# A change to a kernel

A Trainium2 kernel in Tile. Each change is traced through the code before it is run; then its result is given, and at the end why.

## The inputs

From the reference program:

~~~python
D_MODEL = 2048
BATCH = 1
SEQ = 256
DEPTH = 2
CTX_LEN = 256
GRID_W = 64
CHUNK = 128
EPS = 1e-6
A_HEADS = 4
A_DIM = 128
A_WIDTH = A_HEADS * A_DIM
B_HEADS = 8
B_KV_HEADS = 2
HEAD_DIM = 128
B_GROUP = B_HEADS // B_KV_HEADS
B_WIDTH = B_HEADS * HEAD_DIM
B_KV_WIDTH = B_KV_HEADS * HEAD_DIM
WINDOW = 128
ROPE_THETA = 10000.0
ROPE_FREQS = HEAD_DIM // 4
C_GROUPS = 4
C_DIM = 128
C_WIDTH = C_GROUPS * C_DIM
MIX_WIDTH = A_WIDTH + B_WIDTH + C_WIDTH
SPLIT_SIZES = (A_WIDTH, A_WIDTH, A_WIDTH, B_WIDTH, B_KV_WIDTH, B_KV_WIDTH, B_WIDTH, C_WIDTH, C_WIDTH)
IN_COLS = 3 * A_WIDTH + 2 * B_WIDTH + 2 * B_KV_WIDTH + 2 * C_WIDTH
NEG_INF = -1e30
kernel_name = "hybrid_gmlp_swa_fnet_diffusion_trunk"
_drawn_inputs = setup_inputs
def setup_inputs(seed: int = 0) -> dict:
    key = jax.random.key(seed)
    ks = jax.random.split(key, 20)
    nrm = jax.random.normal
    f32 = jnp.float32
    return {
        "x": nrm(ks[0], (BATCH, SEQ, D_MODEL), f32),
        "c": nrm(ks[1], (BATCH, D_MODEL), f32),
        "ctx": nrm(ks[2], (BATCH, CTX_LEN, D_MODEL), f32),
        "c_ctx": nrm(ks[3], (D_MODEL,), f32),
        "w_mod": nrm(ks[4], (DEPTH, D_MODEL, 3 * D_MODEL), f32) * D_MODEL ** -0.5,
        "b_mod": nrm(ks[5], (DEPTH, 3 * D_MODEL), f32) * 0.01,
        "g_pre": 1.0 + 0.01 * nrm(ks[6], (DEPTH, D_MODEL), f32),
        "g_post": 1.0 + 0.01 * nrm(ks[7], (DEPTH, D_MODEL), f32),
        "w_in": nrm(ks[8], (DEPTH, D_MODEL, IN_COLS), f32) * D_MODEL ** -0.5,
        "w_out": nrm(ks[9], (DEPTH, MIX_WIDTH, D_MODEL), f32) * MIX_WIDTH ** -0.5,
        "g_sgu": 1.0 + 0.01 * nrm(ks[10], (DEPTH, A_WIDTH), f32),
        "w_sgu": nrm(ks[11], (DEPTH, A_HEADS, CHUNK, CHUNK), f32) * CHUNK ** -0.5,
        "b_sgu": nrm(ks[12], (DEPTH, A_HEADS, CHUNK), f32) * 0.01,
        "sink": nrm(ks[13], (DEPTH, B_HEADS), f32) * 0.5,
        "w_fourier": nrm(ks[14], (DEPTH, C_GROUPS, C_DIM, C_DIM), f32) * C_DIM ** -0.5,
        "b_fourier": nrm(ks[15], (DEPTH, C_GROUPS, C_DIM), f32) * 0.01,
    }
def setup_inputs(seed=0):
    import zlib
    import numpy as np
    out = dict(_drawn_inputs(seed))
    spreads = {}
    factors = {'b_mod': 3.051,
     'g_pre': 5.301,
     'g_post': 7.411,
     'g_sgu': 8.0,
     'b_sgu': 8.0,
     'sink': 8.0,
     'b_fourier': 8.0}
    for name, (base, spread) in spreads.items():
        noise = np.random.default_rng([zlib.crc32(name.encode()), seed]).standard_normal(out[name].shape)
        drawn = base * np.exp(spread * noise) if base else spread * noise
        out[name] = __import__('jax').numpy.asarray(drawn.astype(out[name].dtype))
    for name, factor in factors.items():
        out[name] = (out[name] * factor).astype(out[name].dtype)
    return out
~~~

## The kernel

This version passes the check below. Parts that the changes do not touch are left out, as marked.

~~~python
from contextlib import ExitStack
import concourse.bass as bass
import concourse.tile as tile
from concourse import mybir
from concourse._compat import with_exitstack
F32 = mybir.dt.float32
F32R = mybir.dt.float32r
BF16 = mybir.dt.bfloat16
AF = mybir.ActivationFunctionType
ALU = mybir.AluOpType
P = 128
D = 2048
KT = D // P
S = 256
T = 2 * S
EPS = 1e-6
SCALE = 128 ** -0.5
NEG = -1e30
ORDER = [0, 1, 2, 3, 12, 13, 14, 15, 4, 5, 6, 7, 8, 9, 10, 11]
PAIRS, ALONE = [0, 2, 4, 6], list(range(8, KT))
COL = dict(au=0, av=512, ag=1024, q=1536, k=2560, v=2816, bg=3072, cx=4096, cg=4608)
def units():
    u = []
    u += [("av", COL["av"], 512, 4 * i, 4) for i in range(4)]
    u += [("au01", COL["au"], 256, 8 * i, 8) for i in range(2)]
    u += [(f"au{h}", COL["au"] + 128 * h, 128, 0, 16) for h in (2, 3)]
    u += [(f"cx{h}", COL["cx"] + 128 * h, 128, 0, 16) for h in range(4)]
    u += [(f"ag{h}", COL["ag"] + 128 * h, 128, 0, 16) for h in range(4)]
    u += [(f"cg{h}", COL["cg"] + 128 * h, 128, 0, 16) for h in range(4)]
    u += [(f"k{h}", COL["k"] + 128 * h, 128, 0, 16) for h in range(2)]
    u += [("v", COL["v"], 256, 8 * i, 8) for i in range(2)]
    u += [(f"q{h}", COL["q"] + 128 * h, 128, 0, 16) for h in range(8)]
    u += [(f"bg{h}", COL["bg"] + 128 * h, 128, 0, 16) for h in range(8)]
    return u
UNITS = units()
UIDX = {}
for _i, _u in enumerate(UNITS):
    UIDX.setdefault(_u[0], []).append(_i)
CONST = [("ident", 128), ("sel", 2), ("selq", 32), ("cos", 256), ("sin", 256), ("cc", 128), ("sc", 128),
# ... lines 40 to 44 left out
NCONST = _o
NFIRST = 162
NKEEP = COFF["m0"][0]
VEC = [("bmod", 48), ("gpre", 16), ("gpost", 16), ("gsgu", 4), ("bf", 4)]
# ... lines 49 to 52 left out
NVEC = _o
@with_exitstack
def trunk_kernel(ctx: ExitStack, tc: tile.TileContext, xT, xhalf, cT, wss, wsl, wmod, win, wout0, wout1, const, vec, rows,
                 wmat, bs, sink, out):
    nc = tc.nc
    V, A, G, PE, DMA = nc.vector, nc.scalar, nc.gpsimd, nc.tensor, nc.sync
    pool = ctx.enter_context(tc.tile_pool(name="sb", bufs=1))
    psum = ctx.enter_context(tc.tile_pool(name="ps", bufs=1, space=bass.MemoryType.PSUM))
    W2K = 7
    cnt = [0]
    def sb(shape, dt, tag, bufs=1):
        cnt[0] += 1
        return pool.tile(shape, dt, tag=tag, bufs=bufs, name=f"{tag}_{cnt[0]}")
    def w2k(shape, dt=F32):
        return sb(shape, dt, "w2k", W2K)
    def mm_ps(name="mm"):
        cnt[0] += 1
        return psum.tile([P, 512], F32, tag="mm", bufs=6, name=f"ps_{name}_{cnt[0]}")
    def ms_ps(name="ms"):
        cnt[0] += 1
        return psum.tile([P, 512], F32, tag="ms", bufs=2, name=f"ps_{name}_{cnt[0]}")
    ct = sb([P, KT, 2], F32, "ct")
    DMA.dma_start(ct, cT)
    vecs = sb([P, 2, NVEC], F32, "vecs")
    DMA.dma_start(vecs, vec)
    cst = sb([P, NKEEP - P], F32, "cst")
    ones = sb([P, P], F32, "ones")
    V.memset(ones, 1.0)
    mhalf = sb([P, 4], F32, "mhalf")
    V.memset(mhalf, -0.5)
    zero4 = sb([P, 4], F32, "zero4")
    V.memset(zero4, 0.0)
    cs = sb([P, KT, 2], F32, "cs")
    A.activation(cs, ct, AF.Silu)
    cpad = sb([P, KT, 32], F32, "kt0")
    V.memset(cpad, 0.0)
    V.tensor_copy(cpad[:, :, 0:2], cs)
    class low:
        def __init__(self, n):
            self.n = n
        def __enter__(self):
            self.p = tc.cur_priority
            tc.cur_priority = self.p + self.n
        def __exit__(self, *a):
            tc.cur_priority = self.p
    def cc(name):
        o, w = COFF[name]
        return cst[:, o - P:o - P + w]
    def vc(l, name):
        o, w = VOFF[name]
        return vecs[:, l, o:o + w]
    identr = sb([P, P], F32R, "identr")
    ident = identr.bitcast(F32)
# ... lines 106 to 109 left out
    def mod_cols(l, cb, ps8):
# ... lines 111 to 115 left out
        else:
            dst = (gs[l] if what == 1 else gg0)[:, sl]
            g = vc(l, "gpre" if what == 1 else "gpost")[:, sl].unsqueeze(2).to_broadcast([P, 4, 2])
            V.scalar_tensor_tensor(out=dst, in0=ps8, scalar=1.0 if what == 1 else 0.0, in1=b,
                                   op0=ALU.add, op1=ALU.add)
            V.tensor_tensor(out=dst, in0=dst, in1=g, op=ALU.mult)
    def mod_start(k0, nk):
        ps = ms_ps("mod")
        n = 2 * P * nk
        for kg in range(4):
            src = wss[PAIRS.index(k0), kg] if nk == 2 else wsl[ALONE.index(k0), kg]
            if nk == 1:
                tags = (("mraw", "mraw", "macc", "vv"), ("mg", "mgl", "yo0 yo1", "yo2 yo3"))[k0 % 2][kg]
            else:
                tags = " ".join(f"{t}{8 + 2 * kg + i}" for i in range(2) for t in ("hh", "hl"))
            tags = tags.split()
            ws, step = [], 4 // len(tags)
            for kk, tag in zip(range(0, 4, step), tags):
                w = sb([P, step, n], F32, tag, 2 if tag == "mraw" else 1)
                DMA.dma_start(w, src[:, kk:kk + step])
                ws += [w[:, i] for i in range(step)]
            for kk in range(4):
                PE.matmul(ps[32 * kk:32 * kk + 32, 0:n], cpad[:, kg * 4 + kk], ws[kk], start=kg == 0,
                          stop=kg == 3, tile_position=(0, 32 * kk))
            if kg < 3:
                yield
        r = w2k([P, n])
        V.transpose(r, ps[:, 0:n])
        yield
        ps = ms_ps("modc")
        rv = r.rearrange("p (j q c) -> p j q c", q=4, c=32)
        for q in range(4):
            PE.matmul(ps[32 * q:32 * q + 32, 0:4 * nk], cc("selq"), rv[:, :, q, 0:2], start=True, stop=True,
                      tile_position=(0, 32 * q))
        v = ps[:, 0:4 * nk].rearrange("p (j s) -> p j s", s=2)
        sl = slice(k0, k0 + nk)
        bm = vc(0, "bmod")
        def wide(c):
            return c.unsqueeze(2).to_broadcast([P, nk, 2])
        V.scalar_tensor_tensor(out=gs[0][:, sl], in0=v[:, 0:nk], scalar=1.0, in1=wide(bm[:, 16 + k0:16 + k0 + nk]),
                               op0=ALU.add, op1=ALU.add)
        V.tensor_tensor(out=gs[0][:, sl], in0=gs[0][:, sl], in1=wide(vc(0, "gpre")[:, sl]), op=ALU.mult)
        V.tensor_tensor(out=sh[0][:, sl], in0=v[:, nk:2 * nk], in1=wide(bm[:, sl]), op=ALU.add)
    def mod_dve(l, cb, red):
        acc = sb([P, 2, 512], F32, "macc")
        for kg in range(4):
            for kk in range(4):
                if kk % 2 == 0:
                    w = sb([P, 2, 512], F32, "mraw", 2)
# ... lines 165 to 174 left out
        t = sb([P, 2, 512], F32, "mraw", 2)
# ... lines 176 to 186 left out
        ps = ms_ps("modc")
# ... lines 188 to 199 left out
                    w = sb([P, 2, 512], F32, "mraw", 2)
# ... lines 201 to 214 left out
        ps = ms_ps("gate")
        PE.matmul(ps, ones, g1[c], start=True, stop=True)
        V.tensor_tensor(out=g1[c], in0=r[0], in1=ps, op=ALU.add)
        V.tensor_tensor(out=g1[c], in0=g1[c], in1=r[1], op=ALU.mult)
    def mod_rest():
        yield from mod_four(0, range(8, 12))
        yield from mod_four(1, range(4, 8))
        yield from mod_four(1, range(0, 4))
        while "acc" not in state:
            yield
        yield from mod_gate1()
    state = {"ctx": [], "phase": "", "owed": 0.0}
    mods = mod_rest()
    LAG = 400
    YF = [5.0, 2.8], [6.0, 5.2]
    RATE = dict(au0=2, cx0=2.2, ag0=2.2, cg0=2.2, k0=2, v0=2, q0=1.8, bg0=2.2, out0=2.8,
                k1=2.5, v1=2.5, q1=1, bg1=0.3, out1=1.4)
    NEAR = [1] * 6 + [0] * 6 + [1, 2, 3]
    LOWC = 60
    YT = 3.0
    GATES = {4: 0}, {0: 1}, {0: 2, 14: 3}, {}
    YH = 2.0
    NX, LATE = 4, 6
    YX, YR, YC, YE = 1.0, 0.8, 1.5, 5.0
    YQ, YA, YB = [5.5, 6.0], [10.0, 8.0], [3.8, 4.0]
    def pace():
        state["owed"] += RATE.get(state["phase"], 0.0) / 2
        while state["owed"] >= 1:
            state["owed"] -= 1
            with low(LAG), tc.issue_after(W.last.ins):
                next(mods, None)
    class Later:
        def __init__(self):
            self.now, self.tasks = 0.0, []
        def add(self, gen, delay=0.0):
            self.tasks.append([self.now + delay, gen])
        def step(self, t):
            d = next(t[1], None)
            if d is None:
                self.tasks.remove(t)
            else:
                t[0] = max(t[0], self.now) + d
        def tick(self, dt):
            self.now += dt
            for t in list(self.tasks):
                if t[0] <= self.now:
                    self.step(t)
        def flush(self):
            while self.tasks:
                self.step(min(self.tasks, key=lambda t: t[0]))
    later = Later()
    HELD = 3
    NHI, NLO, NRAW = 4, 4, 3
    TAIL = [(("mraw", 2), ("mraw", 2)), (("macc", 1), ("ws bsb", 1)),
            (("yo8 yo9", 1), ("yo10 yo11", 1)), (("yo12 yo13", 1), ("yo14 yo15", 1))]
    BACK = 8
    class Stream:
        AHEAD = 3
        def __init__(self):
            self.src, self.out, self.pos, self.stop = [], [], 0, 0
            self.place, self.behind = {}, {}
            for l in range(2):
                def half(name, i, h):
                    return win[l, UIDX[name][i], h]
                for i in range(2):
                    self.src += [half("av", 2 * i, 0), half("au01", i, 0), half("av", 2 * i, 1),
                                 half("av", 2 * i + 1, 0), half("au01", i, 1), half("av", 2 * i + 1, 1)]
                for i, u in enumerate(UNITS):
                    if u[0] not in ("av", "au01"):
                        self.src += [win[l, i, 0], win[l, i, 1]]
                if l == 0:
                    self.src += [wout0[j, i] for j in range(KT) for i in range(2)]
                else:
                    self.src += [wout1[c, i] for c in range(4) for i in range(8)]
                if l == 0:
                    n = len(self.src) - 2 * HELD
                    self.place[n] = (("mraw", 2), ("mraw", 2))
                    self.place[n + 1] = (("macc", 1), ("mg", 1))
            for i, tags in enumerate(TAIL):
                self.place[len(self.src) - len(TAIL) + i] = tags
        def emit(self):
            tags = self.place.get(len(self.out), (("whi", NHI), ("wlo", NLO)))
            r = sb([P, 1024], F32, "raw", NRAW)
            DMA.dma_start(r, self.src[len(self.out)])
            hi, lo = ([sb([P, 1024 // len(t[0].split())], F32R, tag, t[1]) for tag in t[0].split()] for t in tags)
            with ExitStack() as after:
                for i in self.behind.get(len(self.out), ()):
                    after.enter_context(tc.issue_after(i.ins))
                n = 1024 // max(len(hi), len(lo))
                for i in range(0, 1024, n):
                    c = slice(i, i + n)
                    ph, pl = part((hi, lo), c)
                    A.copy(ph, r[:, c])
                    self.last = V.tensor_tensor(out=pl, in0=r[:, c], in1=ph.bitcast(F32), op=ALU.subtract)
            self.out.append((hi, lo))
        def fetch(self):
            while len(self.out) < min(self.pos + 1 + (NEAR[self.pos] if self.pos < len(NEAR) else self.AHEAD), self.stop or len(self.src)):
                self.emit()
        def next(self):
            self.fetch()
            pace()
            self.pos += 1
            return self.out[self.pos - 1]
    W = Stream()
    def mm3(ps, st, mv, start, stop):
        PE.matmul(ps, st[0], mv[0], start=start, stop=False)
        PE.matmul(ps, st[0], mv[1], start=False, stop=False)
        PE.matmul(ps, st[1], mv[0], start=False, stop=stop)
    def part(w, c):
        def of(t):
            if not isinstance(t, list):
                return t[:, c]
            n = t[0].shape[-1]
            return t[c.start // n][:, c.start % n:c.start % n + c.stop - c.start]
        return of(w[0]), of(w[1])
    split = {}
    def split_into(hi, lo, src):
        A.copy(hi, src)
        V.tensor_tensor(out=lo, in0=src, in1=hi.bitcast(F32), op=ALU.subtract)
        return hi, lo
    def split_of(src, tag):
        n = src.shape[-1]
        return split_into(sb([P, n], F32R, tag + "h"), sb([P, n], F32R, tag + "l"), src)
    def rstd_cols(sums, n, dim):
        t = sb([P, 4], F32, "rs_a", 2)
        V.tensor_scalar(out=t[:, :n], in0=sums, scalar1=1.0 / dim, scalar2=EPS, op0=ALU.mult, op1=ALU.add)
        r = sb([P, 4], F32, "rs_b", 2)
        G.tensor_tensor(out=r[:, :n], in0=t[:, :n], in1=mhalf[:, :n], op=ALU.pow)
        return r
    def rstd_diag(sums, n, dim):
        r = rstd_cols(sums, n, dim)
        dg = w2k([P, n, P])
        for j in range(n):
            V.tensor_scalar(out=dg[:, j], in0=ident, scalar1=r[:, j:j + 1], scalar2=None, op0=ALU.mult)
        return dg
    def col_sums(ps, q, n, start=True, stop=True):
        if start:
            PE.matmul(ps[:, 0:n], ones, zero4[:, 0:n], start=True, stop=False)
        for j in range(n):
            PE.matmul(ps[:, j:j + 1], q[:, j * P:(j + 1) * P], ones[:, 0:1], start=False, stop=stop and j == n - 1)
    def bcast(dg, n):
        ps = ms_ps("rb")
        PE.matmul(ps[:, 0:n * P], ones, dg.rearrange("p a b -> p (a b)"), start=True, stop=True)
        return ps
    yo = [None] * KT
    hh = [None] * KT
    hl = [None] * KT
    def new_h(k):
        hh[k] = sb([P, T], F32R, f"hh{k}")
        hl[k] = sb([P, T], F32R, f"hl{k}")
    def h_of(l, k, sl):
        if l == 0:
            return hh[k][:, sl], hl[k][:, sl]
        s, a = sl.start // S, sl.start % S
        t, b = (hh, hl)[s][k], a + sl.stop - sl.start
        return t[:, a:b], t[:, S + a:S + b]
    def make_h(l, k, rb, streams):
        t = w2k([P, T])
        for s in streams:
            sl = slice(s * S, (s + 1) * S)
            rsl = slice((s - streams[0]) * S, (s - streams[0] + 1) * S)
            V.scalar_tensor_tensor(out=t[:, sl], in0=yo[k][:, sl], scalar=gs[l][:, k, s:s + 1],
                                   in1=rb[:, rsl], op0=ALU.mult, op1=ALU.mult)
        for s in streams:
            sl = slice(s * S, (s + 1) * S)
            first = A.activation(h_of(l, k, sl)[0], t[:, sl], AF.Identity, bias=sh[l][:, k, s:s + 1])
        for s in streams:
            sl = slice(s * S, (s + 1) * S)
            hi, lo = h_of(l, k, sl)
            last = V.scalar_tensor_tensor(out=lo, in0=t[:, sl], scalar=sh[l][:, k, s:s + 1],
                                          in1=hi.bitcast(F32), op0=ALU.add, op1=ALU.subtract)
        return first, last
    def add_sq(acc, src, sl, first):
        if first:
            A.activation(acc[:, sl], src, AF.Square)
        else:
            q = w2k([P, T])
            A.activation(q[:, sl], src, AF.Square)
            V.tensor_tensor(out=acc[:, sl], in0=acc[:, sl], in1=q[:, sl], op=ALU.add)
    FULL, LAT, CTX = slice(0, T), slice(0, S), slice(S, T)
    PASS = 0.648 / T
    def tunit(n, sl=None):
        sl = slice(0, n) if sl is None else sl
        ps = mm_ps("t")
        for k in range(KT):
            if k % 8 == 0:
                w = W.next()
            c = slice((k % 8) * P, (k % 8 + 1) * P)
            mm3(ps[:, sl], part(w, c), (hh[k][:, sl], hl[k][:, sl]), k == 0, k == KT - 1)
            later.tick(PASS * n)
        return ps
    def mm2(ps, w, h, k):
        PE.matmul(ps, w[0], h, start=k == 0, stop=False)
        PE.matmul(ps[:, 0:S], w[1], h[:, 0:S], start=False, stop=k == KT - 1)
    def joined(ps):
        t = sb([P, S], F32, "join", 2)
        A.copy(t, ps[:, S:T])
        V.tensor_tensor(out=t, in0=t, in1=ps[:, 0:S], op=ALU.add)
        return t
    def tunit1(streams):
        pss = [mm_ps("t") for _ in streams]
        for k in range(KT):
            if k % 8 == 0:
                w = W.next()
            for s, ps in zip(streams, pss):
                mm2(ps, part(w, slice((k % 8) * P, (k % 8 + 1) * P)), (hh, hl)[s][k], k)
                later.tick(PASS * S)
        return [joined(ps) for ps in pss]
    def hold_unit(ws, sl):
        ps = mm_ps("t")
        for k in range(KT):
            c = slice((k % 8) * P, (k % 8 + 1) * P)
            mm3(ps[:, sl], part(ws[k // 8], c), (hh[k][:, sl], hl[k][:, sl]), k == 0, k == KT - 1)
            later.tick(PASS * (sl.stop - sl.start))
        return ps
    blocks = [(k, 2) for k in PAIRS] + [(k, 1) for k in ALONE]
    def layer(l):
        last = l == 1
        n = S if last else T
        nt = n // P
        ysl = (lambda k: y1[k] if k < 4 else yo[k][:, S:T]) if last else (lambda k: yo[k])
        y1 = {}
        if last:
            a = sb([P, 4, 256], F32, "macc")
            c = [sb([P, 2, S], F32, f"kt{j}") for j in range(2)]
            for j in range(4):
                y1[j], y1[12 + j] = a[:, j], c[j // 2][:, j % 2]
        ytmp = (lambda k: y1.get(k)) if last else ysl
        av = [mm_ps("av") for _ in range(nt)]
        au = [mm_ps("au") for _ in range(2)]
        def start_av(k, ts):
            c = slice((k % 2) * 512, (k % 2 + 1) * 512)
            for t in ts:
                sl = slice(t * P, (t + 1) * P)
                mm3(av[t], h_of(l, k, sl), part(avw, c), k == 0, k == KT - 1)
        def start_au(k):
            for j in range(2):
                c = slice((k % 4) * 256 + j * P, (k % 4) * 256 + (j + 1) * P)
                if last:
                    mm2(au[j], part(auw, c), hh[k], k)
                else:
                    mm3(au[j], part(auw, c), (hh[k], hl[k]), k == 0, k == KT - 1)
            later.tick(PASS * 512 * nt + PASS * n * 2)
        for i, (k0, nk) in enumerate(blocks):
            mod = mod_start(*blocks[i + 1]) if l == 0 and i + 1 < len(blocks) else iter(())
            def step():
                next(mod, None)
            for k in range(k0, k0 + nk):
                made = prep_h(l, k)
            if l == 1 and i == 0:
                W.behind = {len(W.out): made, len(W.out) + 1: made}
                with tc.issue_after(made[0].ins), tc.issue_after(made[1].ins):
                    state["late"]()
            if k0 % 2 == 0:
                avw = W.next()
            if k0 % 4 == 0:
                auw = W.next()
            for _ in range(2 if nk == 2 else 4):
                step()
            start_av(k0, range(nt))
            if nk == 2:
                start_au(k0)
                step()
                step()
                start_av(k0 + 1, range(nt // 2))
            step()
            if nk == 2:
                start_av(k0 + 1, range(nt // 2, nt))
            start_au(k0 + nk - 1)
        if l == 0:
            for k in range(KT):
                yo[k] = sb([P, T], F32, f"yo{k}")
            DMA.dma_start(cst[:, NFIRST - P:], const[:, NFIRST:NKEEP])
            with low(LOWC):
                for name in ("m0", "ct", "nst"):
                    o, w = COFF[name]
                    raw = w2k([P, w])
                    DMA.dma_start(raw, const[:, o:o + w])
                    if w == P:
# ... lines 494 to 501 left out
        bsb = sb([P, 4, P], F32, "bsb")
        DMA.dma_start(bsb, bs[l][None].to_broadcast([P, 4, P]))
        skb = sb([P, 8], F32, "skb")
        DMA.dma_start(skb, sink[l][None].to_broadcast([P, 8]))
        nskb = sb([P, 8], F32, "nskb")
        V.tensor_scalar(out=nskb, in0=skb, scalar1=-1.0, scalar2=None, op0=ALU.mult)
        def branch_a():
            vt = [w2k([P, 512]) for _ in range(nt)]
            ss = sb([P, 4], F32, "ss")
            for j in range(2):
                A.activation(ytmp(j), joined(au[j]) if last else au[j], AF.Gelu_apprx_tanh)
            for t in range(nt):
                A.activation(vt[t], av[t], AF.Gelu_apprx_tanh)
            for t in range(nt):
                A.activation(av[t], vt[t], AF.Square, accum_out=ss[:, t:t + 1])
            r = rstd_cols(ss[:, 0:nt], nt, 512)
            for t in range(nt):
                V.tensor_scalar(out=vt[t], in0=vt[t], scalar1=r[:, t:t + 1], scalar2=None, op0=ALU.mult)
            yield 12.0 if l == 0 else 7.0
            for h in range(4):
                ps = ms_ps("mix")
                for t in range(nt):
                    PE.matmul(ps[:, t * P:(t + 1) * P], vt[t][:, h * P:(h + 1) * P], ws[:, h], start=True, stop=True)
                m = w2k([P, nt, P])
                V.scalar_tensor_tensor(out=m, in0=ps[:, 0:n].rearrange("p (t q) -> p t q", q=P),
                                       scalar=vc(l, "gsgu")[:, h:h + 1],
                                       in1=bsb[:, h].unsqueeze(1).to_broadcast([P, nt, P]),
                                       op0=ALU.mult, op1=ALU.add)
                V.tensor_tensor(out=ytmp(h), in0=ytmp(h), in1=m.rearrange("p t q -> p (t q)"), op=ALU.mult)
                yield (12.0 if h == 1 else 2.0) if l == 0 else (7.0 if h == 1 else 2.0)
        mg = sb([P, 4, 2, P], F32R, "mg"), sb([P, 4, 2, P], F32R, "mgl")
        def fourier_mats():
            for j, nm in enumerate(("cc", "sc")):
                ps = ms_ps("mg")
                PE.matmul(ps, cc(nm), wf.rearrange("p g d -> p (g d)"), start=True, stop=True)
                split_into(mg[0][:, :, j], mg[1][:, :, j], ps.rearrange("p (g d) -> p g d", d=P))
            yield 0.0
        def fourier(g, ps):
            e = w2k([P, n // S, 2, P])
            p2 = ps[:, 0:n].rearrange("p (s t) -> p s t", t=S)
            A.copy(e[:, :, :, 0:1], ps[:, 0:n].rearrange("p (s j t) -> p s j t", j=2, t=P)[:, :, :, 0:1])
# ... lines 543 to 562 left out
            A.activation(ytmp(12 + g), z[:, 0:n], AF.Identity, bias=vc(l, "bf")[:, g:g + 1])
        def rope(hi, lo, ps, ctx=None):
            if ctx is None and hi.shape[-1] > S:
                ctx = ps[:, S:T]
# ... lines 567 to 578 left out
        kt, vv = [], None
        rots, nrot = [], [0]
        def attention(h, ps):
# ... lines 582 to 623 left out
            o, pts = None, []
            def pv(half):
                for j in range(2):
                    kk = 2 * half + j
# ... lines 628 to 647 left out
        def gate(k, ps):
            assert not last or k < 4 or k in state["ctx"]
            th = w2k([P, n])
            A.activation(th, ps[:, 0:n], AF.Tanh, scale=0.5)
            V.scalar_tensor_tensor(out=th, in0=th, scalar=1.0, in1=ps[:, 0:n], op0=ALU.add, op1=ALU.mult)
            V.scalar_tensor_tensor(out=ysl(k), in0=th, scalar=0.5, in1=ysl(k) if 4 <= k < 12 else ytmp(k), op0=ALU.mult, op1=ALU.mult)
        later.add(branch_a())
        later.add(fourier_mats(), 3.0)
        later.tick(0.0)
        state["phase"] = f"au{l}"
        for h in (2, 3):
            ps = tunit1([0])[0] if last else tunit(n)
            A.activation(ytmp(h), ps[:, 0:n], AF.Gelu_apprx_tanh)
        after_start(l)
        state["phase"] = f"cx{l}"
        for g in range(4):
            ps = tunit1([0])[0] if last else tunit(n)
            later.add(fourier(g, ps))
            later.tick(0.0)
# ... lines 667 to 676 left out
        r = sb([P, 4, S], F32, "mgl")
# ... lines 678 to 684 left out
        vv = sb([P, 1024], F32R, "vv"), sb([P, 1024], F32R, "mg")
# ... lines 686 to 707 left out
        src = [ysl(k) for k in range(KT)]
        for i, k in enumerate(ORDER):
            new_h(i)
            A.copy(hh[i][:, 0:n], src[k])
            V.tensor_tensor(out=hl[i][:, 0:n], in0=src[k], in1=hh[i][:, 0:n].bitcast(F32), op=ALU.subtract)
    def o_evac(j, ps, o, acc, streams, first):
        for s in streams:
            sl = slice(s * S, (s + 1) * S)
# ... lines 716 to 718 left out
    def out_proj():
        acc = sb([P, T], F32, "acc")
        state["phase"] = "out0"
        for j in range(KT - HELD):
            ps = tunit(T)
            yo[j] = sb([P, T], F32, f"yo{j}")
            o_evac(j, ps, yo[j], acc, [0, 1], j == 0)
        held = []
        W.stop = len(W.src) // 2
        state["phase"] = ""
        for j in range(KT - HELD, KT):
            held.append([W.next(), W.next()])
            ps = hold_unit(held[-1], LAT)
            yo[j] = sb([P, T], F32, f"yo{j}")
            o_evac(j, ps, yo[j], acc, [0], False)
        later.add(boundary(acc), 1.0)
        for j in range(KT - HELD, KT):
            ps = hold_unit(held[j - KT + HELD], CTX)
            if j < KT - 1:
                with low(200):
                    o_evac(j, ps, yo[j], acc, [1], False)
        state["late"] = lambda: o_evac(KT - 1, ps, yo[KT - 1], acc, [1], False)
        W.stop = 0
        later.flush()
        return acc
    def finish():
# ... lines 745 to 758 left out
        sums = sb([P, 2, 4], F32, "sums")
# ... lines 760 to 765 left out
        def evac(c, t, ps):
# ... lines 767 to 770 left out
            if c == 2:
                V.tensor_reduce(out=tot[:, t:t + 1], in_=sums[:, t, 0:3], axis=mybir.AxisListType.X, op=ALU.add)
                V.tensor_scalar(out=tot[:, t:t + 1], in0=tot[:, t:t + 1], scalar1=1.0 / D, scalar2=EPS,
                                op0=ALU.mult, op1=ALU.add)
        def close(t, ps):
            ms, r = (sb([P, 1], F32, t, 2) for t in ("rs_a", "rs_b"))
            V.tensor_scalar(out=ms, in0=sums[:, t, 3:4], scalar1=1.0 / D, scalar2=tot[:, t:t + 1], op0=ALU.mult,
                            op1=ALU.add)
            G.tensor_tensor(out=r, in0=ms, in1=mhalf[:, 0:1], op=ALU.pow)
            V.tensor_tensor(out=gy[3, t], in0=ps, in1=g1[3], op=ALU.mult)
            for c, i, n in ((0, 0, 256), (0, 256, 256), (1, 0, 512), (3, 0, 512), (2, 0, 512)):
                sl = slice(i, i + n)
                o = gy[c, t][:, sl]
                if c == 3:
                    A.activation(o, o, AF.Copy, scale=r)
                    G.tensor_tensor(out=o, in0=o, in1=x1[c, t], op=ALU.add)
                else:
                    V.scalar_tensor_tensor(out=o, in0=o, scalar=r, in1=x1[c, t][:, sl], op0=ALU.mult, op1=ALU.add)
                DMA.dma_start(out[t * P:(t + 1) * P, c * 512 + i:c * 512 + i + n], o)
        for c in range(4):
# ... lines 791 to 807 left out
            evac(c, 1, pss[1])
        close(1, pss[1])
    rbs = {}
    def rms_of(s, acc, wait):
        ps = ms_ps("rs")
        col_sums(ps, acc, 2)
        dg = rstd_diag(ps[:, 0:2], 2, D)
        yield wait
        return bcast(dg, 2)[:, 0:S]
    def boundary(acc):
        x0s = []
        def load():
            x0s.append(sb([P, 4, S], F32, "raw", NRAW))
            DMA.dma_start(x0s[-1], xhalf[0, len(x0s) - 1])
        for _ in range(2):
            load()
        r0 = yield from rms_of(0, acc[:, LAT], 2.2)
        cs_ps = mm_ps("rs2")
        pend = []
        for k in range(KT):
            if k in (4, 8):
                load()
            V.tensor_tensor(out=yo[k][:, LAT], in0=yo[k][:, LAT], in1=r0, op=ALU.mult)
            (G if k % 2 else V).tensor_tensor(out=yo[k][:, LAT], in0=yo[k][:, LAT], in1=x0s[k // 4][:, k % 4],
                                              op=ALU.add)
            q = w2k([P, S])
            A.activation(q, yo[k][:, LAT], AF.Square)
            pend.append(q)
            if k % NX == NX - 1:
                yield YX
                for i, q in enumerate(pend):
                    kk = k + 1 - len(pend) + i
                    c = slice(32 * (kk % 4), 32 * (kk % 4) + 32)
                    PE.matmul(cs_ps[c, 0:S], ones[:, 0:32], q, start=kk < 4, stop=kk >= KT - 4,
                              tile_position=(0, 32 * (kk % 4)))
                pend = []
        row = w2k([P, S])
        V.tensor_copy(row, cs_ps[:, 0:S])
        yield YR
        ps = ms_ps("rs")
        for j in range(2):
            PE.matmul(ps[:, j:j + 1], row[:, j * P:(j + 1) * P], cc("sel")[:, 0:1], start=True, stop=True)
        dg = rstd_diag(ps[:, 0:2], 2, D)
        yield 2.4
        rb = bcast(dg, 2)
        r = sb([P, S], F32, "rbs", 2)
        V.tensor_copy(r, rb[:, 0:S])
        rbs[0] = r
    def boundary_ctx(acc):
        r = sb([P, S], F32, "rbs", 2)
        r0 = yield from rms_of(1, acc[:, CTX], 3.2)
        A.copy(r, r0)
        acc1 = acc[:, CTX]
        for k in range(KT + LATE):
            if k < KT:
                V.tensor_tensor(out=yo[k][:, CTX], in0=yo[k][:, CTX], in1=r, op=ALU.mult)
                G.dma_start(yo[k][:, CTX], xhalf[1, k // 4][:, k % 4], accum_op=ALU.add)
            i = k - LATE
            if i >= 0:
                q = w2k([P, S]) if i else acc1
                A.activation(q, yo[i][:, CTX], AF.Square)
                if i:
                    V.tensor_tensor(out=acc1, in0=acc1, in1=q, op=ALU.add)
            if k % 2:
                yield YC
        yield YE
        r0 = yield from rms_of(1, acc1, 4.0)
        r = sb([P, S], F32, "rbs", 2)
        V.tensor_copy(r, r0)
        for i, k in enumerate([12, 13, 14, 15] + list(range(12))):
            make_h(1, k, r, [1])
            state["ctx"].append(k)
            if i % 2:
                yield YH
    LOWB = 100
    def lowered(gen):
        while True:
            with low(LOWB):
                d = next(gen, None)
            if d is None:
                return
            yield d
    def after_start(l):
        if l == 1:
            later.add(lowered(boundary_ctx(state["acc"])))
    def prep_h(l, k):
        new_h(k)
        if l == 0:
            return make_h(0, k, rb0, [0, 1])
        return make_h(1, k, rbs[0], [0])
    with tc.manual_schedule(engines={mybir.EngineType.PE}):
        raw = w2k([P, NFIRST])
        DMA.dma_start(raw, const[:, 0:NFIRST])
        A.copy(identr, raw[:, 0:P])
        A.copy(cst[:, 0:NFIRST - P], raw[:, P:])
        for k in range(KT):
            yo[k] = sb([P, T], F32, f"yo{k}")
            DMA.dma_start(yo[k], xT[k])
        acc0 = sb([P, T], F32, "acc")
        for k in range(KT):
            add_sq(acc0, yo[k], FULL, k == 0)
        m = mod_start(*blocks[0])
        next(m)
        ps = ms_ps("rs")
        col_sums(ps, acc0, 4)
        dg = rstd_diag(ps[:, 0:4], 4, D)
        next(m)
        rb = bcast(dg, 4)
        rb0 = w2k([P, T])
        V.tensor_copy(rb0, rb)
        next(m)
        W.emit()
        W.emit()
        list(m)
        layer(0)
        state["acc"] = out_proj()
        layer(1)
        finish()
def _consts():
    import numpy as np
    f = np.float32
    t, d = np.arange(S), np.arange(P)
# ... lines 930 to 932 left out
    axis, half, fr = d // 64, (d // 32) % 2, d % 32
# ... lines 934 to 942 left out
    sel = np.stack([d % 32 == 0, d % 32 == 1], 1)
# ... lines 944 to 947 left out
def kernel(x, c, ctx, c_ctx, w_mod, b_mod, g_pre, g_post, w_in, w_out, g_sgu, w_sgu, b_sgu, sink,
# ... lines 949 to 954 left out
    A = np.ascontiguousarray
# ... lines 956 to 984 left out
    ins, args = {}, []
    for name, a in arrays.items():
        ins[f"in_{name}_dram"] = a
        args.append(nc.dram_tensor(f"in_{name}_dram", a.shape, _mybir.dt.from_np(a.dtype), kind="ExternalInput").ap())
    args.append(nc.dram_tensor("out_0_dram", (S, D), _mybir.dt.from_np(np.dtype("float32")),
# ... lines 990 to 996 left out
~~~

## The check

Each version is built for the chip and then run in the instruction-level simulator with its race detector on. The run must end, and the outputs must be finite and agree with the reference within bounds. A version can fail by a data race, a semaphore race, a deadlock, NaN or inf, wrong values, a read of memory that it has not written, or a refusal by the build. The simulator fills memory that was never written with NaN and refuses most reads of bytes that still belong to an earlier tile. Tile gives a tile its slot at its first write; tiles of one tag take their slots in the order in which the code first writes them, while other ready work may be reordered; a deadlock over slots is found when the kernel is built. The race detector takes semaphore waits and drains, with what follows from them, as order. Queue order serves between TensorE's matmuls and transposes, except in the row-tile case below; on another engine it does not order a compute instruction's write after an earlier compute instruction's read, whatever the distance. It also counts as data races, when nothing orders them, two engines on one PSUM bank and 32-partition quadrant, reads included; two matmuls from different row tiles of one tiling mode into one bank and quadrant; and two Pool instructions in which different Q7 cores both read or both write the same 16 partitions, the cores being counted from each operand's start partition. A wait on an engine's compute instruction covers its earlier compute instructions. Most reads of SBUF or PSUM bytes last written under another tensor's name are refused, padding included.

## Change 1, to the kernel above

~~~diff
--- before.py
+++ after.py
@@ -17,7 +17,7 @@
 SCALE = 128 ** -0.5
 NEG = -1e30
 ORDER = [0, 1, 2, 3, 12, 13, 14, 15, 4, 5, 6, 7, 8, 9, 10, 11]
-PAIRS, ALONE = [0, 2, 4, 6], list(range(8, KT))
+PAIRS, ALONE = [0], list(range(KT))
 COL = dict(au=0, av=512, ag=1024, q=1536, k=2560, v=2816, bg=3072, cx=4096, cg=4608)
 def units():
     u = []
@@ -71,10 +71,9 @@
     def ms_ps(name="ms"):
         cnt[0] += 1
         return psum.tile([P, 512], F32, tag="ms", bufs=2, name=f"ps_{name}_{cnt[0]}")
+    yo = [sb([P, T], F32, f"yo{k}") for k in range(KT)]
     ct = sb([P, KT, 2], F32, "ct")
-    DMA.dma_start(ct, cT)
     vecs = sb([P, 2, NVEC], F32, "vecs")
-    DMA.dma_start(vecs, vec)
     cst = sb([P, NKEEP - P], F32, "cst")
     ones = sb([P, P], F32, "ones")
     V.memset(ones, 1.0)
@@ -83,10 +82,8 @@
     zero4 = sb([P, 4], F32, "zero4")
     V.memset(zero4, 0.0)
     cs = sb([P, KT, 2], F32, "cs")
-    A.activation(cs, ct, AF.Silu)
     cpad = sb([P, KT, 32], F32, "kt0")
     V.memset(cpad, 0.0)
-    V.tensor_copy(cpad[:, :, 0:2], cs)
     class low:
         def __init__(self, n):
             self.n = n
@@ -125,7 +122,8 @@
         for kg in range(4):
             src = wss[PAIRS.index(k0), kg] if nk == 2 else wsl[ALONE.index(k0), kg]
             if nk == 1:
-                tags = (("mraw", "mraw", "macc", "vv"), ("mg", "mgl", "yo0 yo1", "yo2 yo3"))[k0 % 2][kg]
+                odd = ("hh14 hl14", "hh15 hl15") if k0 < 8 else ("yo0 yo1", "yo2 yo3")
+                tags = (("mraw", "mraw", "macc", "vv"), ("mg", "mgl") + odd)[k0 % 2][kg]
             else:
                 tags = " ".join(f"{t}{8 + 2 * kg + i}" for i in range(2) for t in ("hh", "hl"))
             tags = tags.split()
@@ -229,7 +227,10 @@
     YF = [5.0, 2.8], [6.0, 5.2]
     RATE = dict(au0=2, cx0=2.2, ag0=2.2, cg0=2.2, k0=2, v0=2, q0=1.8, bg0=2.2, out0=2.8,
                 k1=2.5, v1=2.5, q1=1, bg1=0.3, out1=1.4)
-    NEAR = [1] * 6 + [0] * 6 + [1, 2, 3]
+    NEAR = [0] * 14 + [1, 2, 3]
+    LOADS = [1, 1, 1, 2, 1, 1, 1, 1, 1, 0, 2, 0, 1, 0, 0, 0]
+    SPLITS = [1, 1, 1, 2, 0, 1, 0, 2, 1, 1, 0, 2, 0, 1, 0, 0]
+    NEXT = 9
     LOWC = 60
     YT = 3.0
     GATES = {4: 0}, {0: 1}, {0: 2, 14: 3}, {}
@@ -267,20 +268,26 @@
     NHI, NLO, NRAW = 4, 4, 3
     TAIL = [(("mraw", 2), ("mraw", 2)), (("macc", 1), ("ws bsb", 1)),
             (("yo8 yo9", 1), ("yo10 yo11", 1)), (("yo12 yo13", 1), ("yo14 yo15", 1))]
+    AU2 = [(("hh12 hl12", 1), ("hh13 hl13", 1)), (("yo4 yo5", 1), ("yo6 yo7", 1))]
     BACK = 8
     class Stream:
         AHEAD = 3
         def __init__(self):
             self.src, self.out, self.pos, self.stop = [], [], 0, 0
+            self.raws = []
             self.place, self.behind = {}, {}
             for l in range(2):
                 def half(name, i, h):
                     return win[l, UIDX[name][i], h]
                 for i in range(2):
-                    self.src += [half("av", 2 * i, 0), half("au01", i, 0), half("av", 2 * i, 1),
-                                 half("av", 2 * i + 1, 0), half("au01", i, 1), half("av", 2 * i + 1, 1)]
+                    a = [half("av", 2 * i, 0), half("au01", i, 0), half("av", 2 * i, 1),
+                         half("av", 2 * i + 1, 0), half("au01", i, 1), half("av", 2 * i + 1, 1)]
+                    if l == 0:
+                        a.insert(3 - i, half("au2", 0, i))
+                        self.place[len(self.src) + 3 - i] = AU2[i]
+                    self.src += a
                 for i, u in enumerate(UNITS):
-                    if u[0] not in ("av", "au01"):
+                    if u[0] not in ("av", "au01") + ("au2",) * (l == 0):
                         self.src += [win[l, i, 0], win[l, i, 1]]
                 if l == 0:
                     self.src += [wout0[j, i] for j in range(KT) for i in range(2)]
@@ -292,21 +299,32 @@
                     self.place[n + 1] = (("macc", 1), ("mg", 1))
             for i, tags in enumerate(TAIL):
                 self.place[len(self.src) - len(TAIL) + i] = tags
+        def load(self):
+            r = sb([P, 1024], F32, "raw", NRAW)
+            DMA.dma_start(r, self.src[len(self.raws)])
+            self.raws.append(r)
+        def emitting(self, cut=1024):
+            if len(self.raws) == len(self.out):
+                self.load()
+            n = len(self.out)
+            r = self.raws[n]
+            tags = self.place.get(n, (("whi", NHI), ("wlo", NLO)))
+            hi, lo = ([sb([P, 1024 // len(t[0].split())], F32R, tag, t[1]) for tag in t[0].split()] for t in tags)
+            self.out.append((hi, lo))
+            cut = min(cut, 1024 // max(len(hi), len(lo)))
+            for i in range(0, 1024, cut):
+                c = slice(i, i + cut)
+                ph, pl = part((hi, lo), c)
+                with ExitStack() as after:
+                    for i in self.behind.get(n, ()):
+                        after.enter_context(tc.issue_after(i.ins))
+                    A.copy(ph, r[:, c])
+                yield
+                self.last = V.tensor_tensor(out=pl, in0=r[:, c], in1=ph.bitcast(F32), op=ALU.subtract)
+                yield
         def emit(self):
-            tags = self.place.get(len(self.out), (("whi", NHI), ("wlo", NLO)))
-            r = sb([P, 1024], F32, "raw", NRAW)
-            DMA.dma_start(r, self.src[len(self.out)])
-            hi, lo = ([sb([P, 1024 // len(t[0].split())], F32R, tag, t[1]) for tag in t[0].split()] for t in tags)
-            with ExitStack() as after:
-                for i in self.behind.get(len(self.out), ()):
-                    after.enter_context(tc.issue_after(i.ins))
-                n = 1024 // max(len(hi), len(lo))
-                for i in range(0, 1024, n):
-                    c = slice(i, i + n)
-                    ph, pl = part((hi, lo), c)
-                    A.copy(ph, r[:, c])
-                    self.last = V.tensor_tensor(out=pl, in0=r[:, c], in1=ph.bitcast(F32), op=ALU.subtract)
-            self.out.append((hi, lo))
+            for _ in self.emitting():
+                pass
         def fetch(self):
             while len(self.out) < min(self.pos + 1 + (NEAR[self.pos] if self.pos < len(NEAR) else self.AHEAD), self.stop or len(self.src)):
                 self.emit()
@@ -341,22 +359,20 @@
         r = sb([P, 4], F32, "rs_b", 2)
         G.tensor_tensor(out=r[:, :n], in0=t[:, :n], in1=mhalf[:, :n], op=ALU.pow)
         return r
-    def rstd_diag(sums, n, dim):
-        r = rstd_cols(sums, n, dim)
-        dg = w2k([P, n, P])
-        for j in range(n):
-            V.tensor_scalar(out=dg[:, j], in0=ident, scalar1=r[:, j:j + 1], scalar2=None, op0=ALU.mult)
-        return dg
     def col_sums(ps, q, n, start=True, stop=True):
         if start:
             PE.matmul(ps[:, 0:n], ones, zero4[:, 0:n], start=True, stop=False)
         for j in range(n):
             PE.matmul(ps[:, j:j + 1], q[:, j * P:(j + 1) * P], ones[:, 0:1], start=False, stop=stop and j == n - 1)
-    def bcast(dg, n):
+    wz = sb([P, T], BF16, "join", 2)
+    def warm(ps, n):
+        for _ in range(n):
+            PE.matmul(ps, wz[:, 0:P], wz, start=True, stop=True)
+    def bcast(r, n):
         ps = ms_ps("rb")
-        PE.matmul(ps[:, 0:n * P], ones, dg.rearrange("p a b -> p (a b)"), start=True, stop=True)
+        for j in range(n):
+            PE.matmul(ps[:, j * P:(j + 1) * P], r[:, j:j + 1].to_broadcast([P, P]), ident, start=True, stop=True)
         return ps
-    yo = [None] * KT
     hh = [None] * KT
     hl = [None] * KT
     def new_h(k):
@@ -368,7 +384,9 @@
         s, a = sl.start // S, sl.start % S
         t, b = (hh, hl)[s][k], a + sl.stop - sl.start
         return t[:, a:b], t[:, S + a:S + b]
-    def make_h(l, k, rb, streams):
+    def make_h(l, k, rb, streams, between=()):
+        if streams[0] == 0:
+            new_h(k)
         t = w2k([P, T])
         for s in streams:
             sl = slice(s * S, (s + 1) * S)
@@ -378,6 +396,7 @@
         for s in streams:
             sl = slice(s * S, (s + 1) * S)
             first = A.activation(h_of(l, k, sl)[0], t[:, sl], AF.Identity, bias=sh[l][:, k, s:s + 1])
+        next(iter(between), None)
         for s in streams:
             sl = slice(s * S, (s + 1) * S)
             hi, lo = h_of(l, k, sl)
@@ -427,7 +446,7 @@
             mm3(ps[:, sl], part(ws[k // 8], c), (hh[k][:, sl], hl[k][:, sl]), k == 0, k == KT - 1)
             later.tick(PASS * (sl.stop - sl.start))
         return ps
-    blocks = [(k, 2) for k in PAIRS] + [(k, 1) for k in ALONE]
+    blocks = [(k, 2) for k in range(0, 8, 2)] + [(k, 1) for k in range(8, KT)]
     def layer(l):
         last = l == 1
         n = S if last else T
@@ -441,45 +460,93 @@
                 y1[j], y1[12 + j] = a[:, j], c[j // 2][:, j % 2]
         ytmp = (lambda k: y1.get(k)) if last else ysl
         av = [mm_ps("av") for _ in range(nt)]
-        au = [mm_ps("au") for _ in range(2)]
+        au = [mm_ps("au") for _ in range(2)] + [ms_ps("au") for _ in range(1 - l)]
+        ws_ = {}
+        def take(k, which=(0,)):
+            for i in which:
+                if k % (2, 4, 8)[i] == 0:
+                    ws_[i] = W.next()
         def start_av(k, ts):
+            avw = ws_[0]
             c = slice((k % 2) * 512, (k % 2 + 1) * 512)
             for t in ts:
                 sl = slice(t * P, (t + 1) * P)
                 mm3(av[t], h_of(l, k, sl), part(avw, c), k == 0, k == KT - 1)
-        def start_au(k):
-            for j in range(2):
-                c = slice((k % 4) * 256 + j * P, (k % 4) * 256 + (j + 1) * P)
+        def start_au(k, heads=(0, 1, 2)):
+            for j in heads[:3 - l]:
+                if j == 2:
+                    c, auw = slice((k % 8) * P, (k % 8 + 1) * P), ws_[2]
+                else:
+                    c, auw = slice((k % 4) * 256 + j * P, (k % 4) * 256 + (j + 1) * P), ws_[1]
                 if last:
                     mm2(au[j], part(auw, c), hh[k], k)
                 else:
                     mm3(au[j], part(auw, c), (hh[k], hl[k]), k == 0, k == KT - 1)
             later.tick(PASS * 512 * nt + PASS * n * 2)
-        for i, (k0, nk) in enumerate(blocks):
-            mod = mod_start(*blocks[i + 1]) if l == 0 and i + 1 < len(blocks) else iter(())
-            def step():
-                next(mod, None)
+        if l == 0:
+            for k in range(KT):
+                m = mod_start(k + 1, 1) if k + 1 < KT else iter([None] * 4)
+                def mods_next():
+                    for _ in range(4):
+                        next(m)
+                    for _ in range(LOADS[k]):
+                        W.load()
+                def h_next():
+                    todo = SPLITS[k]
+                    if k + 1 < KT:
+                        list(m)
+                        e = W.emitting(512) if todo else iter(())
+                        next(e, None)
+                        make_h(0, k + 1, rb0, [0, 1], e)
+                        list(e)
+                        todo -= todo > 0
+                    for _ in range(todo):
+                        W.emit()
+                if k % 2 == 0:
+                    take(k)
+                if k >= NEXT:
+                    mods_next()
+                    start_av(k, range(nt))
+                    if k == KT - 2:
+                        first_stage.close()
+                    h_next()
+                    if k >= KT - 2:
+                        for _ in range(2):
+                            with low(LAG), tc.issue_after(W.last.ins):
+                                next(mods)
+                    take(k, (1, 2))
+                    start_au(k)
+                elif k == 0:
+                    start_av(0, range(nt))
+                    mods_next()
+                    warm(au[2], 3)
+                    h_next()
+                    warm(au[2], 6)
+                    take(0, (1,))
+                    start_au(0, (0, 1))
+                else:
+                    start_av(k, range(nt))
+                    take(k, (1,))
+                    start_au(k, (0,))
+                    mods_next()
+                    start_au(k, (1,))
+                    h_next()
+                    if k in (2, 8):
+                        ws_[2] = W.next()
+                    for i in range(0 if k == 2 else k, k + 1 if k > 1 else 0):
+                        start_au(i, (2,))
+        for i, (k0, nk) in enumerate(blocks if l else ()):
             for k in range(k0, k0 + nk):
-                made = prep_h(l, k)
-            if l == 1 and i == 0:
+                made = make_h(1, k, rbs[0], [0])
+            if i == 0:
                 W.behind = {len(W.out): made, len(W.out) + 1: made}
                 with tc.issue_after(made[0].ins), tc.issue_after(made[1].ins):
                     state["late"]()
-            if k0 % 2 == 0:
-                avw = W.next()
-            if k0 % 4 == 0:
-                auw = W.next()
-            for _ in range(2 if nk == 2 else 4):
-                step()
+            take(k0, (0, 1))
             start_av(k0, range(nt))
             if nk == 2:
                 start_au(k0)
-                step()
-                step()
-                start_av(k0 + 1, range(nt // 2))
-            step()
-            if nk == 2:
-                start_av(k0 + 1, range(nt // 2, nt))
+                start_av(k0 + 1, range(nt))
             start_au(k0 + nk - 1)
         if l == 0:
             for k in range(KT):
@@ -508,7 +575,7 @@
         def branch_a():
             vt = [w2k([P, 512]) for _ in range(nt)]
             ss = sb([P, 4], F32, "ss")
-            for j in range(2):
+            for j in range(len(au)):
                 A.activation(ytmp(j), joined(au[j]) if last else au[j], AF.Gelu_apprx_tanh)
             for t in range(nt):
                 A.activation(vt[t], av[t], AF.Gelu_apprx_tanh)
@@ -517,7 +584,7 @@
             r = rstd_cols(ss[:, 0:nt], nt, 512)
             for t in range(nt):
                 V.tensor_scalar(out=vt[t], in0=vt[t], scalar1=r[:, t:t + 1], scalar2=None, op0=ALU.mult)
-            yield 12.0 if l == 0 else 7.0
+            yield 9.0 if l == 0 else 7.0
             for h in range(4):
                 ps = ms_ps("mix")
                 for t in range(nt):
@@ -528,7 +595,7 @@
                                        in1=bsb[:, h].unsqueeze(1).to_broadcast([P, nt, P]),
                                        op0=ALU.mult, op1=ALU.add)
                 V.tensor_tensor(out=ytmp(h), in0=ytmp(h), in1=m.rearrange("p t q -> p (t q)"), op=ALU.mult)
-                yield (12.0 if h == 1 else 2.0) if l == 0 else (7.0 if h == 1 else 2.0)
+                yield (4.0 if h == 1 else 2.0) if l == 0 else (7.0 if h == 1 else 2.0)
         mg = sb([P, 4, 2, P], F32R, "mg"), sb([P, 4, 2, P], F32R, "mgl")
         def fourier_mats():
             for j, nm in enumerate(("cc", "sc")):
@@ -655,7 +722,7 @@
         later.add(fourier_mats(), 3.0)
         later.tick(0.0)
         state["phase"] = f"au{l}"
-        for h in (2, 3):
+        for h in range(len(au), 4):
             ps = tunit1([0])[0] if last else tunit(n)
             A.activation(ytmp(h), ps[:, 0:n], AF.Gelu_apprx_tanh)
         after_start(l)
@@ -811,9 +878,9 @@
     def rms_of(s, acc, wait):
         ps = ms_ps("rs")
         col_sums(ps, acc, 2)
-        dg = rstd_diag(ps[:, 0:2], 2, D)
+        r = rstd_cols(ps[:, 0:2], 2, D)
         yield wait
-        return bcast(dg, 2)[:, 0:S]
+        return bcast(r, 2)[:, 0:S]
     def boundary(acc):
         x0s = []
         def load():
@@ -847,9 +914,9 @@
         ps = ms_ps("rs")
         for j in range(2):
             PE.matmul(ps[:, j:j + 1], row[:, j * P:(j + 1) * P], cc("sel")[:, 0:1], start=True, stop=True)
-        dg = rstd_diag(ps[:, 0:2], 2, D)
+        r = rstd_cols(ps[:, 0:2], 2, D)
         yield 2.4
-        rb = bcast(dg, 2)
+        rb = bcast(r, 2)
         r = sb([P, S], F32, "rbs", 2)
         V.tensor_copy(r, rb[:, 0:S])
         rbs[0] = r
@@ -890,35 +957,52 @@
     def after_start(l):
         if l == 1:
             later.add(lowered(boundary_ctx(state["acc"])))
-    def prep_h(l, k):
-        new_h(k)
-        if l == 0:
-            return make_h(0, k, rb0, [0, 1])
-        return make_h(1, k, rbs[0], [0])
-    with tc.manual_schedule(engines={mybir.EngineType.PE}):
+    EN = mybir.EngineType
+    first_stage = ExitStack()
+    with tc.manual_schedule(engines={EN.PE}):
+        first_stage.enter_context(tc.manual_schedule(engines={EN.DVE, EN.Activation, EN.SP}))
+        DMA.dma_start(ct, cT)
+        for k in range(KT):
+            DMA.dma_start(yo[k], xT[k])
         raw = w2k([P, NFIRST])
         DMA.dma_start(raw, const[:, 0:NFIRST])
+        DMA.dma_start(vecs, vec)
+        V.memset(wz, 0.0)
+        A.activation(cs, ct, AF.Silu)
+        V.tensor_copy(cpad[:, :, 0:2], cs)
+        sq, idle = mm_ps("rs2"), mm_ps("idle")
+        for k in range(KT):
+            q = w2k([P, T])
+            A.activation(q, yo[k], AF.Square)
+            warm(idle, 1)
+            c = slice(32 * (k % 4), 32 * (k % 4) + 32)
+            PE.matmul(sq[c], ones[:, 0:32], q, start=k < 4, stop=k >= KT - 4, tile_position=(0, 32 * (k % 4)))
         A.copy(identr, raw[:, 0:P])
         A.copy(cst[:, 0:NFIRST - P], raw[:, P:])
-        for k in range(KT):
-            yo[k] = sb([P, T], F32, f"yo{k}")
-            DMA.dma_start(yo[k], xT[k])
-        acc0 = sb([P, T], F32, "acc")
-        for k in range(KT):
-            add_sq(acc0, yo[k], FULL, k == 0)
-        m = mod_start(*blocks[0])
+        row = w2k([P, T])
+        A.copy(row, sq)
+        m = mod_start(0, 1)
         next(m)
+        warm(idle, 2)
         ps = ms_ps("rs")
-        col_sums(ps, acc0, 4)
-        dg = rstd_diag(ps[:, 0:4], 4, D)
+        for j in range(4):
+            PE.matmul(ps[:, j:j + 1], row[:, j * P:(j + 1) * P], cc("sel")[:, 0:1], start=True, stop=True)
+        r0 = rstd_cols(ps[:, 0:4], 4, D)
         next(m)
-        rb = bcast(dg, 4)
-        rb0 = w2k([P, T])
-        V.tensor_copy(rb0, rb)
+        warm(idle, 2)
+        rb = bcast(r0, 4)
+        rb0 = sb([P, T], F32, "acc")
+        A.copy(rb0, rb)
         next(m)
-        W.emit()
-        W.emit()
+        next(m)
+        W.load()
+        warm(idle, 3)
         list(m)
+        warm(idle, 4)
+        e = W.emitting(512)
+        next(e)
+        make_h(0, 0, rb0, [0, 1], e)
+        list(e)
         layer(0)
         state["acc"] = out_proj()
         layer(1)
~~~

### Trace

1. Hunks in order.
- `PAIRS, ALONE`: layer-0 modulation now reads `wsl[0..15]`.
- `yo` tiles are created at the top. The `ct` and `vecs` DMAs, the Silu and the `cpad` copy move to the end of the function.
- `mod_start`: odd blocks below 8 use tags hh14/hl14/hh15/hl15; later ones use yo0..yo3.
- `NEAR`, `LOADS`, `SPLITS`, `NEXT`, `AU2` are set: a new prefetch order with au2 inside the first loop.
- `Stream`: `load` and the generator `emitting`; `behind` now wraps only the ACT copy.
- `rstd_diag` goes; `bcast` takes a broadcast column of `r`; `warm` and `wz` (tag join) are added.
- `make_h` calls `new_h` and steps `between`.
- `layer`: `au[2]` sits in an ms bank, with a new layer-0 loop.
- `branch_a`, `rms_of`, `boundary` follow. The prologue computes squares by PE and puts rb0 in tag acc.

2. Stream order against consumption, layer 0. After the inserts the list is: 0 av0h0, 1 au01_0h0, 2 av0h1, 3 au2h0, 4 av1h0, 5 au01_0h1, 6 av1h1, 7 av2h0, 8 au01_1h0, 9 au2h1, 10 av2h1, 11 av3h0, 12 au01_1h1, 13 av3h1. `self.place[len(self.src) + 3 - i]` gives 3 and then 7+2=9, which are the au2 places. Consumption: k=0 takes 0, 1; k=2 takes 2, then 3 by `if k in (2, 8)`; k=4 takes 4, 5; k=6 takes 6; k=8 takes 7, 8, 9; k=10 takes 10; k=12 takes 11, 12; k=14 takes 13. All match. au2 is then dropped from the later units only for l=0, and `range(len(au), 4)` asks for 3 in layer 0 and 2, 3 in layer 1. Layer 0 keeps 12+2N+32 entries, so `len(W.src) // 2` still holds.

3. Does any `W.next` find its entry unfinished? `self.out.append` now precedes the writes, but `list(e)` runs before the next take. Entry 0 comes from the prologue. Splits add 1 (k=0), 2 (k=1), 3 (k=2), 4–5 (k=3), 6 (k=5), 7–8 (k=7), 9 (k=8), 10 (k=9), 11–12 (k=11), 13 (k=13). Each precedes its take.

4. Raw slots, three, with SP in manual order: can a load wait on a later split? Load n needs split n-3. k=3 loads 4, 5 (splits 1, 2 done at k=0, 1); k=7 loads 9 (6 at k=5); k=8 loads 10 (7 at k=7); k=10 loads 11, 12 (8 at k=7, 9 at k=8); k=12 loads 13 (10 at k=9). No load waits forward.

5. whi/wlo, four slots, entries 0,1,2,4,5,6,7,8,10,11,12,13. Entry 5 (k=3) replaces 0 (av, k≤1). Entry 6 (k=5) replaces 2 (av, k≤3). Entry 8 (k=7) replaces 4 (k≤5). Entry 10 (k=9) replaces 6 (k≤7). Entry 12 (k=11) replaces 7, whose last reader is `start_av(9)`. Entry 13 (k=13) replaces 10, last read by `start_av(11)`, traced at k=11. So ACT never waits on a PE instruction that is behind it.

6. Borrowed tags. Entry 3 in hh12/hl12/hh13/hl13 is read until `start_au(7, (2,))`; `new_h(12)` comes at k=11. mod 1,3,5,7 use hh14..hl15, the last at k=6; `new_h(14)` comes at k=13. Sizes: `[P, 2, 256]` fp32 is 2 KiB, equal to `[P, T]`. Entry 9 in yo4..yo7 is split at k=8; `make_h(0, 7)` ran at k=6. mod 9 puts weights in yo0..yo3 at k=9 or later (traced at k=8), after `make_h(0, 3)` at k=2. The new `yo[k]` tiles come after the loop.

7. Correction to step 6: mod 9 is created at k=8 and loaded there by `mods_next`.

8. ms banks, two. Question: with `au[2]` holding one, can the mod chain run? Prologue: mod0 holds one; rs takes the other, is read by the scale of `rstd_cols`, then rb takes it and `A.copy(rb0, rb)` frees it. The fourth `next(m)` does kg=3 and `V.transpose`, freeing mod0; modc follows. In the loop mod(k+1) takes the free bank, the transpose frees it inside `mods_next`, then modc takes it and its DVE reads precede the next mod. One bank suffices. mm: sq and idle end before the six av/au tiles need every slot; idle is never read, so its last `warm` ends it.

9. `au[2]` contents. At k=0 `warm(au[2], 9 in all)` writes zeros; at k=2 `for i in range(0 ...)` runs i=0,1,2, and i=0 has `start=True`. The PSUM page of the Trainium skill says first_mm clears the bank's bits and overwrites, so the product starts fresh. k=3..8 add one i each; k≥9 `start_au(k)` uses heads 0,1,2. All sixteen terms occur once, and stop is on k=15. Heads 0 and 1 at k=1..8 are also once each.

10. `bcast`: stationary `r[:, j:j+1].to_broadcast([P, P])`, moving `ident`: out[m,t] = Σ r[k,j]·ident[k,t] = r[t,j], which is what ones × diagonal gave. Both are fp32 in SBUF, with partition step one row; the stationary one has free step 0. Four starts in one bank on disjoint columns lose no data, as only bits are cleared and nothing accumulates later. `ident` is written by `A.copy(identr, ...)` before `bcast`.

11. Prologue sums. `sq[c]` gets classes k%4 in its own quadrant, start for k<4, column tiles only, so no row-tile pair. All 128 rows are written before `A.copy(row, sq)`. `sel` column 0 picks rows 0, 32, 64, 96, giving the whole sum per token. `raw` covers 162 columns = ident, sel, selq. q tiles: 7 w2k slots less `raw`, each freed by its PE matmul; `raw` is released by copies behind the squares, none of which needs its slot.

12. Moved reads: cs is written before the `cpad` copy reads it, and cpad and vecs before `mod_start` reads them; `wz` is memset before the first `warm`. Lines 106 to 109 are left out, and whether they read `vecs` is not visible. `wz` is 1 KiB bf16 in tag join, whose other tiles are 1 KiB; no new tag is added, so space does not grow.

13. `emitting(512)` inside `make_h`: copy half 0, then the subtraction at `next(iter(between), None)`, then half 1 in `list(e)`. For entries 3 and 9 cut is 512, matching the 512-column pieces. The reused name `i` cannot disturb a `range` iterator. The lost NoSync edge for the DVE subtract orders nothing that data dependences do not.

14. rs_b now lives across the yield to `bcast`. Two slots: `boundary_ctx` holds one, and `branch_a` uses another at once on DVE; a third comes only after the first bcast. No cycle.

15. `first_stage.close()` at k=14, inside the PE schedule, then `next(mods)` at k=14 and 15. mod_four and mod_dve are partly left out; printed tags macc and mraw were last used by mod 14, read at k=13. `W.last` exists. At k=15 `iter([None] * 4)` satisfies four bare `next` calls.

16. Layer 1: `make_h(1, k, rbs[0], [0])` does `new_h`, and stream 1 does not, so hl from `boundary_ctx` lands in the same tile. `heads[:2]` avoids `ws_[2]`.

17. Weighing: no printed line yields a fault. The riskiest new access is the second au2 split over yo4..yo7 at k=8, closed by `make_h(0, k + 1, ...)` having read yo7 at k=6; next is the single ms bank, closed by the transpose in `mods_next`. The remaining doubt lies in the left-out mod and host lines. The forecast is a pass.

Verdict before the run: it passes the check (chance of passing: 77 in 100).

### Result

The version passed the check.

## Why change 1 passed

A near version deadlocked:

~~~text
DeadlockException: Deadlock detected!
Tile hl12_245_1162 (needed by I-1169, InstTensorScalarPtr from kernel.py::403) is waiting for a slot of tag 'hl12' of pool 'sb' (bufs=1); all of that tag's slots are held by hl12_116_492.
Tile raw_334_1553 (needed by I-1554, InstDMACopy from kernel.py::304) is waiting for a slot of tag 'raw' of pool 'sb' (bufs=3); all of that tag's slots are held by raw_229_1069, raw_230_1071, raw_257_1217.
Tile mraw_288_1391 (needed by I-1392, InstDMACopy from kernel.py::163) is waiting for a slot of tag 'mraw' of pool 'sb' (bufs=2); all of that tag's slots are held by mraw_263_1258, mraw_264_1264.
[cut]
~~~

From that version to this one:

~~~diff
--- before.py
+++ after.py
@@ -532,5 +532,5 @@
                     start_au(k, (1,))
                     h_next()
-                    if k == 2:
+                    if k in (2, 8):
                         ws_[2] = W.next()
                     for i in range(0 if k == 2 else k, k + 1 if k > 1 else 0):
~~~

The weak place is the borrowed storage of the first au2 half, stream entry 3: `AU2[0]` puts it in tags hh12, hl12, hh13 and hl13, each with one slot. Layer 0 later writes its own hh12/hl12 in `make_h(0, 12, ...)`, traced at k=11, so PE must have finished with entry 3 before k=12.

The line `if k in (2, 8): ws_[2] = W.next()` ensures this. At k=8, which is below `NEXT`, the else branch calls only `take(k, (1,))`, and `take(k, (1, 2))` from k=9 on never meets k % 8 == 0. So this line alone makes entry 9 the au2 weight, and entry 3 is last read by `start_au(7, (2,))`.

With `if k == 2`, entry 3 stays the weight up to k=15. Columns 512 to 1023 lie in hl12 and hl13, so k=12..15 read hl12_116_492. The new hl12 tile must wait for those reads, while `start_av(12)`, earlier in the fixed PE order, needs the new tile. The message says this: hl12_245_1162 waits for hl12_116_492. hh12 is not named, as its last reads end at k=11. The raw and mraw waits are likely downstream. The deciding rule, slot release after all accessors plus PE's manual order, comes from code and message.

On a chip. No chip run of this version is shown, and a pass in the simulator leaves that open.

The trace in hindsight. The forecast was right. Steps 2 and 6 decided it: step 2 quotes `if k in (2, 8)` and has k=8 take entry 9, and step 6 ends entry 3's reads at `start_au(7, (2,))`, before `new_h(12)` at k=11. False statements. Step 1 says the prologue computes squares by PE; `A.activation(q, yo[k], AF.Square)` squares on ACT, and PE only sums. Step 6 says "at k=9 or later"; mod 9 is created and loaded at k=8, as step 7 corrects. Step 13 says the lost edge orders nothing that data dependences do not; it put the DVE subtract behind `made[1]`, which no data dependence does, and the pass shows that this order was not needed. Recounts hold: SPLITS sums to 13, LOADS to 13 with entry 0 loaded in the prologue, 112 entries per layer. Step 17 ranks entry 9 in yo4..yo7 as riskiest, whereas the near run broke at entry 3 in hl12. Steps 12 and 15 left doubts on unprinted lines; the pass settles them for this check.

To carry over. When weights are prefetched into single-slot tags that later tiles reuse, follow each weight variable to its last read and confirm the line that replaces it runs before the new tile is needed on the in-order engine.
